# A change to a kernel

A Trainium2 kernel in raw Bass. Each change is traced through the code before it is run; then its result is given, and at the end why.

## The inputs

From the reference program:

~~~python
D_MODEL = 1024
BATCH = 1
SEQ = 256
DEPTH = 2
GRID_W = 64
CTX_LEN = 256
NA_HEADS = 8
NA_HEAD_DIM = 64
NA_WIDTH = NA_HEADS * NA_HEAD_DIM
NA_KR_MAX = 8
NA_KC = 16
SC_WIDTH = D_MODEL - NA_WIDTH
SC_CONV_W = 3
IN_WIDTH = 3 * NA_WIDTH + 3 * SC_WIDTH
CONF_CONV_W = 31
N_EXPERTS = 16
N_GROUPS = 4
EXPERTS_PER_GROUP = N_EXPERTS // N_GROUPS
TOP_K = 2
EXPERT_FF = 512
N_EVEN = (DEPTH + 1) // 2
N_ODD = DEPTH // 2
EPS = 1e-6
kernel_name = "hybrid_natten_shortconv_conformer_grouped_moe_dit"
SPLITS = [NA_WIDTH, 2 * NA_WIDTH, 3 * NA_WIDTH, 3 * NA_WIDTH + SC_WIDTH, 3 * NA_WIDTH + 2 * SC_WIDTH]
_drawn_inputs = setup_inputs
def setup_inputs(seed: int = 0) -> dict:
    key = jax.random.key(seed)
    ks = iter(jax.random.split(key, 32))
    nrm = lambda shape, s: jax.random.normal(next(ks), shape, jnp.float32) * s
    d = D_MODEL
    return {
        "x": nrm((BATCH, SEQ, d), 1.0),
        "c": nrm((BATCH, d), 1.0),
        "ctx": nrm((BATCH, CTX_LEN, d), 1.0),
        "c_ctx": nrm((d,), 1.0),
        "norm1_g": 1.0 + nrm((DEPTH, d), 0.02),
        "norm2_g": 1.0 + nrm((DEPTH, d), 0.02),
        "w_mod": nrm((DEPTH, d, 6 * d), 0.5 * d ** -0.5),
        "b_mod": nrm((DEPTH, 6 * d), 0.02),
        "na_w_in": nrm((N_EVEN, d, IN_WIDTH), d ** -0.5),
        "na_rpb": nrm((N_EVEN, NA_HEADS, 2 * NA_KR_MAX - 1, 2 * NA_KC - 1), 0.02),
        "sc_conv_w": nrm((N_EVEN, SC_CONV_W, SC_WIDTH), SC_CONV_W ** -0.5),
        "ab_w_out": nrm((N_EVEN, d, d), d ** -0.5),
        "cf_pw1_w": nrm((N_ODD, d, 2 * d), d ** -0.5),
        "cf_pw1_b": nrm((N_ODD, 2 * d), 0.02),
        "cf_dw_w": nrm((N_ODD, CONF_CONV_W, d), CONF_CONV_W ** -0.5),
        "cf_dw_b": nrm((N_ODD, d), 0.02),
        "cf_ln_g": 1.0 + nrm((N_ODD, d), 0.02),
        "cf_ln_b": nrm((N_ODD, d), 0.02),
        "cf_pw2_w": nrm((N_ODD, d, d), d ** -0.5),
        "cf_pw2_b": nrm((N_ODD, d), 0.02),
        "router_w": nrm((d, N_EXPERTS), d ** -0.5),
        "router_b": nrm((N_EXPERTS,), 0.01),
        "moe_w1": nrm((DEPTH, N_EXPERTS, d, EXPERT_FF), d ** -0.5),
        "moe_w3": nrm((DEPTH, N_EXPERTS, d, EXPERT_FF), d ** -0.5),
        "moe_w2": nrm((DEPTH, N_EXPERTS, EXPERT_FF, d), EXPERT_FF ** -0.5),
        "final_g": 1.0 + nrm((d,), 0.02),
    }
def setup_inputs(seed=0):
    import zlib
    import numpy as np
    out = dict(_drawn_inputs(seed))
    spreads = {}
    factors = {'na_rpb': 64.0,
     'cf_pw1_b': 5.407,
     'cf_ln_g': 16.992,
     'cf_ln_b': 7.218,
     'cf_pw2_b': 13.894,
     'final_g': 8.093}
    for name, (base, spread) in spreads.items():
        noise = np.random.default_rng([zlib.crc32(name.encode()), seed]).standard_normal(out[name].shape)
        drawn = base * np.exp(spread * noise) if base else spread * noise
        out[name] = __import__('jax').numpy.asarray(drawn.astype(out[name].dtype))
    for name, factor in factors.items():
        out[name] = (out[name] * factor).astype(out[name].dtype)
    return out
~~~

## The kernel

This version passes the check below. Parts that the changes do not touch are left out, as marked.

~~~python
from contextlib import ExitStack
import concourse.bass as bass
from concourse import mybir
F32 = mybir.dt.float32
F32R = mybir.dt.float32r
I32 = mybir.dt.int32
ALU = mybir.AluOpType
ACT = mybir.ActivationFunctionType
AX = mybir.AxisListType
P = 128
D = 1024
KC = D // P
SEQ = 256
CTX = 256
NT = SEQ // P
# ... lines 16 to 25 left out
EXPERTS = 16
GROUPS = 4
PER_GROUP = EXPERTS // GROUPS
FF = 512
FC = FF // P
TILES = GROUPS + 1
LOOPS = (GROUPS, GROUPS - 1)
PICKS = GROUPS - 1 + PER_GROUP
# ... lines 34 to 42 left out
QUAD = 32
QW = D // 4
C_ID, C_TRI, C_ROW = 0, P, 2 * P
C_SLOT = C_ROW + TILES * P
# ... lines 47 to 50 left out
C_STACK = C_OFF + PER_GROUP ** 2
C_TOK = C_STACK + QUAD
C_N = C_TOK + NT
# ... lines 54 to 60 left out
BA, BB, BC, BY, BT, BX = (0, 2), (1, 3), 3, 4, 6, 7
# ... lines 62 to 122 left out
PER = {
# ... lines 124 to 126 left out
    "gathered": (lambda L: 1, lambda L: 4 * L),
    "xg_rounded": (lambda L: 2, lambda L: 8 * L),
    "xg_rest": (lambda L: 2, lambda L: 8 * L),
    "silu_set": (lambda L: PER_GROUP, lambda L: 4 * PER_GROUP * L),
    "hid_set": (lambda L: PER_GROUP, lambda L: 4 * PER_GROUP * L),
    "hid_T": (lambda L: PER_GROUP, lambda L: 4 * PER_GROUP * L),
# ... lines 133 to 147 stand in the diff
class Turn:
    def __init__(self, L, g, sems, spill=None, spill_raw=None, after=None):
        self.L, self.g, self.sems, self.spill, self.spill_raw, self.after = L, g, sems, spill, spill_raw, after or {}
    def wait(self, eng, name, k):
        if name in self.after:
            eng.wait_ge(self.sems[name], self.after[name] + k)
            return
        per, base = (f(self.L) for f in PER[name])
        if self.spill is None:
            eng.wait_ge(self.sems[name], self.g * per + (base + k))
        elif k <= 0:
            eng.wait_ge(self.sems[name], GROUPS * per + base + k)
        else:
            eng.wait_ge(self.spill[name], k)
    def sem(self, name):
        return (self.sems if self.spill is None else self.spill)[name]
    def loaded(self, eng, j):
        u = MOE_U[self.L] + j
        if self.spill is None:
            eng.wait_ge(self.sems["raw_in"][u % RAW], self.g * (16 * W_GROUP // RAW) + 16 * (u // RAW + 1))
        else:
            eng.wait_ge(self.spill_raw[u % RAW], 16 * (j // RAW + 1))
    def loaded_sem(self, j):
        u = MOE_U[self.L] + j
# ... lines 172 to 178 stand in the diff
        def sem(name):
            return stack.enter_context(nc.semaphore(name))
        raw = sb("raw", [P, RAW, UNIT])
        whi = sb("whi", [P, SPL, UNIT], F32R)
        wlo = sb("wlo", [P, SPL, UNIT], F32R)
        xres = sb("xres", [P, NT, D])
# ... lines 185 to 192 left out
        cst = sb("cst", [P, C_N])
# ... lines 194 to 200 left out
        places = sb("places", [P, GROUPS], I32)
# ... lines 202 to 205 left out
        def at(name, shape, kb, dt=F32, base=None):
            n = 4
            for s in shape[1:]:
                n *= s
            where = (arena if base is None else base) + int(kb * 1024)
            assert base is not None or int(kb * 1024) + n <= room, (name, kb, room)
            return nc.alloc_sbuf_tensor_at(name, shape, dt, offset=where)
# ... lines 213 to 239 left out
        htok = at("htok", [P, NT, D], 0)
# ... lines 241 to 246 left out
        yg = at("yg", [P, D], 34)
        yhi = at("yhi", [P, D], 38, F32R)
        ylo = at("ylo", [P, D], 42, F32R)
        pick = at("pick", [P, NT, PICKS * P], 8)
        spread_of = at("spread_of", [P, PER_GROUP, SEQ], 46, F32R)
        spread = at("spread", [P, SEQ], 51, F32R)
# ... lines 253 to 257 left out
        rt = at("rt", [P, 14, NT, EXPERTS], 55)
        junk = at("junk", [P, NT, D], 16)
        pairs = at("pairs", [P, 2, NT * GROUPS, PER_GROUP ** 2], 57.5)
        wsel = at("wsel", [P, 2, NT, PER_GROUP], 59.5)
# ... lines 262 to 267 stand in the diff
                at("yhi3", [P, D], 0, F32R, base=keep_at))
        y_lo = (ylo, at("ylo1", [P, D], 8, F32R, base=mods_at), at("ylo2", [P, D], 16, F32R, base=mods_at),
# ... lines 270 to 287 left out
        ps = stack.enter_context(nc.psum_tensor("ps", [P, 8, HALF], F32))
        ident = cst[:, C_ID:C_ID + P]
# ... lines 290 to 345 left out
        vec = sem("vec")
# ... lines 347 to 351 left out
        y_clear = sem("y_clear")
        gathered = sem("gathered")
# ... lines 354 to 359 stand in the diff
        hid_set = sem("hid_set")
        hid_T = sem("hid_T")
        hidT_rounded = sem("hidT_rounded")
        hidT_rest = sem("hidT_rest")
        y_scaled = sem("y_scaled")
        y_rounded = sem("y_rounded")
        y_rest = sem("y_rest")
        scattered = sem("scattered")
        x_added = sem("x_added")
# ... lines 369 to 384 left out
        spill = {n: sem(f"spill_{n}") for n in SPILL_SEMS}
        spill_raw = [sem(f"spill_raw_in{i}") for i in range(RAW)]
        sems = {"w_rounded": w_rounded, "w_used": w_used, "unit_done": unit_done, "xg_rounded": xg_rounded,
# ... lines 388 to 390 left out
                "gathered": gathered, "picked": sem("picked"), "spread_T": sem("spread_T"),
                "spread_set": sem("wide_spread_set")}
        def spill_turn():
            return Turn(0, GROUPS, sems, spill, spill_raw)
        def wide_turn(i):
            return Turn(1, GROUPS - 1 + i, sems, after={n: v + i * ONE_WIDE[n] for n, v in AFTER_LOOP.items()})
# ... lines 397 to 411 left out
        def _(eng):
# ... lines 413 to 480 left out
            eng.dma_start(xres[:], x[0].rearrange("(t p) d -> p t d", p=P)).then_inc(x_in, 16)
# ... lines 482 to 504 left out
        def _(eng):
# ... lines 506 to 521 left out
            def mod_fill(v, dst):
                eng.wait_ge(mod_out[v % 2], 16 * (v // 2))
                eng.dma_start(dst, mod_scratch[v].partition_broadcast(P)).then_inc(mod_in[v], 16)
# ... lines 525 to 532 left out
            eng.dma_start(bias_scratch, rpbt[:].unsqueeze(1).broadcast_to([HEADS * 7, GRID_W, P])).then_inc(rpb_out, 16)
# ... lines 534 to 544 left out
            for h in range(HEADS):
                eng.wait_ge(bias_in[h], 64)
                full = bias[:, h].rearrange("p t (r c) -> p (t r) c", r=ROWS)
                mask = cst[:, C_MASK:C_MASK + GRID_W].unsqueeze(1).broadcast_to([P, NT * ROWS, GRID_W])
                nc.gpsimd.tensor_tensor(full, full, mask, ALU.add).then_inc(bias_masked, 1)
# ... lines 550 to 557 left out
            mod_move(6)
            def mod_next(v):
                mod_fill(v, mods[:, (v - 6) * D:(v - 5) * D])
# ... lines 561 to 571 stand in the diff
            mod_next(7)
            tokens_out(0)
            eng.wait_ge(places_set, 1)
# ... lines 575 to 581 stand in the diff
            mod_next(8)
            for ch in range(KC):
                eng.wait_ge(gate_set, ch + 1)
# ... lines 585 to 596 left out
            eng.wait_ge(h_set, 4)
            eng.dma_start(mods[:, 0:D], final_g.partition_broadcast(P)).then_inc(final_in, 16)
            tokens_out(1)
# ... lines 600 to 606 stand in the diff
                fetch_rows(1, e - 1)
            eng.wait_ge(rows_of, 16 * 8)
            eng.wait_ge(final_in, 16)
            eng.wait_ge(mod_bias_in, 16 * 5)
        @block.scalar
        def _(eng):
# ... lines 613 to 624 left out
            def norm(n, srcs, dsts, ready=lambda i: None):
                for i, (s, d) in enumerate(zip(srcs, dsts)):
                    ready(i)
                    A.activation(d, s, ACT.Square, accum_out=stat[:, 0, i:i + 1]).then_inc(squares, 1)
                eng.wait_ge(meansq, n)
                A.activation(stat[:, 2, 0:len(srcs)], stat[:, 1, 0:len(srcs)], ACT.Sqrt).then_inc(root, 1)
# ... lines 631 to 638 left out
            eng.dma_start(cst[:], consts).then_inc(consts_in, 16)
# ... lines 640 to 693 left out
            for n in range(4):
                tile_done(eng, 12 + n)
                A.mul(qT[:, n, :], ps[:, n % 4, 0:SEQ], float(DH) ** -0.5).then_inc(proj_taken, 1)
# ... lines 697 to 727 left out
            def gate_copy(tn):
                tn.wait(eng, "spread_T", 1)
                A.copy(gate_of[:], ps[:, BX, GATES:GATES + PER_GROUP]).then_inc(tn.sem("spread_set"), 1)
            def spread_copy(tn, a):
                tn.wait(eng, "spread_T", 2 + a)
                A.copy(spread_of[:, 2 * a:2 * a + 2, :].rearrange("p e n -> p (e n)"), ps[:, BX, :]).then_inc(tn.sem("spread_set"), 1)
            def experts(L):
                table(ACT.Sqrt)
                norm(2 + 2 * L, [xres[:, 0], xres[:, 1]], [junk[:, 0], junk[:, 1]], lambda t: eng.wait_ge(x_mixed, 8 * L + 7 + t))
# ... lines 737 to 744 left out
                A.activation(rt[:, 0].rearrange("p t n -> p (t n)"), ps[:, BX, 0:NT * EXPERTS], ACT.Sigmoid).then_inc(route_act, 1)
# ... lines 746 to 751 left out
                def y_round(tn):
                    tn.wait(eng, "y_scaled", 1)
                    A.copy(yhi[:], yg[:]).then_inc(tn.sem("y_rounded"), 1)
                def y_round_halves(tn):
                    for a in range(2):
                        cut = slice(a * HALF, (a + 1) * HALF)
                        tn.wait(eng, "y_scaled", a + 1)
                        A.copy(yhi[:, cut], yg[:, cut]).then_inc(tn.sem("y_rounded"), 1)
                def xg_copy(done):
                    for a in range(2):
                        A.copy(xghi[:, 4 * a:4 * a + 4, :], ps[:, a, :].rearrange("p (k n) -> p k n", k=4)).then_inc(done, 1)
                def xg_round(g, ahead=0):
# ... lines 764 to 773 stand in the diff
                            if j == HID_T[e] + 6:
                                hidT_round(tn, e)
                        round_turn(tn, j)
                    hidT_round(tn, PER_GROUP - 1)
                    for j in range(W_GROUP, W_GROUP + ahead):
                        round_turn(tn, j)
                    if ahead:
                        xg_round(tn.g, 1)
                def wide_xg_round(tn, i, e):
                    tn.wait(eng, "gathered", e + i)
                    for a in range(2):
                        A.copy((xghi, xg2hi)[e % 2][:, 4 * a:4 * a + 4, :],
                               ps[:, WIDE_XG[e] + a, :].rearrange("p (k n) -> p k n", k=4)).then_inc(tn.sem("xg_rounded"), 1)
                def wide_y_round(tn, e):
                    if e < PER_GROUP - 1:
                        tn.wait(eng, "y_scaled", e + 1)
                        A.copy(y_hi[e][:], yg[:]).then_inc(tn.sem("y_rounded"), 1)
                        return
                    for a in range(2):
                        cut = slice(a * HALF, (a + 1) * HALF)
                        tn.wait(eng, "y_scaled", e + 1 + a)
                        A.copy(y_hi[e][:, cut], yg[:, cut]).then_inc(tn.sem("y_rounded"), 1)
                def wide(i):
# ... lines 797 to 800 left out
                    for j in range(W_GROUP):
# ... lines 802 to 804 left out
                        if j == 8 and i == 0:
                            y_round(Turn(L, GROUPS - 1, sems))
# ... lines 807 to 827 left out
                turn(Turn(L, LOOPS[L] - 1, sems), ahead=0)
                if L == 0:
                    y_round_halves(Turn(L, GROUPS, sems))
                else:
                    xg_round(LOOPS[L])
# ... lines 833 to 835 left out
                with eng.If(over > 0):
                    if L == 0:
                        tn = spill_turn()
                        tn.wait(eng, "gathered", 1)
                        xg_copy(tn.sem("xg_rounded"))
                        turn(tn, 0, 0)
                        y_round(tn)
# ... lines 843 to 845 left out
                    tn.wait(eng, "x_added", 4)
# ... lines 847 to 851 left out
            def round_second(k):
                while second and second[0][1] - SECOND_W < k:
# ... lines 854 to 860 stand in the diff
                    n = 12 + 2 * t + a
                    eng.wait_ge(h_T, n + 1)
# ... lines 863 to 900 left out
            norm(5, [xres[:, 0], xres[:, 1]], [junk[:, 0], junk[:, 1]],
                 lambda t: wide_turn(0).wait(eng, "x_added", 2 + 2 * t))
        @block.vector
        def _(eng):
            V = nc.vector
            own = [0]
            def link(ins):
                own[0] += 1
                ins.then_inc(vec, 1)
                eng.wait_ge(vec, own[0])
# ... lines 911 to 933 left out
            def mean_eps(n, count):
                eng.wait_ge(squares, n)
                V.tensor_scalar(stat[:, 1, 0:count], stat[:, 0, 0:count], 1.0 / D, EPS, ALU.mult, ALU.add).then_inc(meansq, 1)
# ... lines 937 to 941 left out
            def modulated(dst, t, shift):
                V.scalar_tensor_tensor(out=dst[:, t, :], in0=dst[:, t, :], scalar=stat[:, 0, t:t + 1], in1=shift,
                                       op0=ALU.mult, op1=ALU.add).then_inc(h_set, 1)
# ... lines 945 to 964 left out
            for k in range(KC):
                for i in range(2):
                    V.tensor_scalar(xT[i][:, k, :], xT[i][:, k, :], smod[:, KC + k, i:i + 1], smod[:, k, i:i + 1],
                                    ALU.mult, ALU.add).then_inc(early_h, 1)
# ... lines 969 to 1020 left out
            def mix(n, base, gate, tmp, extra=None):
# ... lines 1022 to 1029 left out
                V.tensor_tensor(xres[:, t, cols_], xres[:, t, cols_], tmp[:, n % 2, :], ALU.add).then_inc(x_mixed, 1)
# ... lines 1031 to 1050 left out
            def experts(L):
# ... lines 1052 to 1058 left out
                V.memset(spread[:].bitcast(F32), 0.0).then_inc(y_clear, 1)
                mod_sum((7, 11)[L])
                eng.wait_ge(mod_row, (6, 10)[L])
                V.memset(ps[:, BY:BY + 2, :], 0.0).then_inc(y_clear, 1)
# ... lines 1063 to 1090 left out
                V.tensor_tensor(r(ONE, GROUPS), r(W4, GROUPS), r(EQ, 1).broadcast_to([P, NT, GROUPS]), ALU.is_equal).then_inc(routed, 1)
# ... lines 1092 to 1112 left out
                else:
# ... lines 1114 to 1126 left out
                    link(V.tensor_reduce(r(POS, 1), r(T1, GROUPS), AX.X, ALU.add))
                for t in range(NT):
                    V.tensor_scalar(pick[:, t, 0:slots * P], cst[:, C_ROW:C_ROW + slots * P], rt[:, POS, t, 0:1], None, ALU.is_equal) \
                     .then_inc(pick_set, 1)
                for t in range(NT):
                    V.tensor_scalar(diag[:, t, :], ident, rt[:, POS, t, 0:1], None, ALU.mult).then_inc(pos_diag, 1)
                link(V.tensor_tensor(q0, q0, q1, ALU.max))
                link(V.tensor_reduce(rt[:, T1].rearrange("p t (g e) -> p (t g) e", e=PER_GROUP), by_pair(q0), AX.X, ALU.add))
                link(V.tensor_scalar(r(GSEL), r(T1), 1.5, None, ALU.is_lt))
                one_b = rt[:, ONE, :, 0:GROUPS].unsqueeze(3).broadcast_to([P, NT, GROUPS, PER_GROUP])
                link(V.tensor_tensor(grp(GSEL), grp(GSEL), one_b, ALU.mult))
                link(V.tensor_tensor(r(T1), r(GSEL), sco, ALU.mult))
                link(V.tensor_reduce(r(T2, 1), r(T1), AX.X, ALU.add))
                link(V.reciprocal(r(EQ, 1), r(T2, 1)))
                V.tensor_tensor(r(GATE), r(T1), r(EQ, 1).broadcast_to([P, NT, EXPERTS]), ALU.mult).then_inc(routed, 1)
# ... lines 1142 to 1146 left out
                                    ALU.subtract).then_inc(tn.sem("unit_done"), 1)
                def spill_remainder(tn):
                    for a in range(2):
# ... lines 1150 to 1157 stand in the diff
                    for a in range(2):
                        tn.wait(eng, "y_rounded", a + 1)
                        V.tensor_tensor(ylo[:, cuts[a]], yg[:, cuts[a]], yhi[:, cuts[a]], ALU.subtract).then_inc(tn.sem("y_rest"), 1)
                def xg_remainder(g, ahead=0):
                    for a in range(2):
                        eng.wait_ge(xg_rounded, g * 2 + (8 * L + 1 + a + 2 * ahead))
                        V.tensor_tensor(xglo[:, 4 * a:4 * a + 4, :], ps[:, a, :].rearrange("p (k n) -> p k n", k=4),
# ... lines 1165 to 1170 stand in the diff
                    tn.wait(eng, "y_rounded", 1)
                    V.tensor_tensor(ylo[:], yg[:], yhi[:], ALU.subtract).then_inc(tn.sem("y_rest"), 1)
                def x_add(tn, i, bank=BX):
                    t, half = i // 2, i % 2
                    tn.wait(eng, "scattered", i + 1)
                    dst = xres[:, t, half * HALF:(half + 1) * HALF]
                    V.tensor_tensor(dst, dst, ps[:, bank, :], ALU.add).then_inc(tn.sem("x_added"), 1)
                def set_spread(column):
                    return V.tensor_scalar(spread[:], posB[:], column, None, ALU.is_equal)
                def hid_mul(tn, e):
# ... lines 1181 to 1184 left out
                    elif tn.spill is None:
                        at_ = tn.g * PER_GROUP + e
                        gates = gturn[:].rearrange("p t e -> p (t e)")
                        gate = gates[:, at_:at_ + 1] if isinstance(at_, int) else gates[:, bass.ds(at_, 1)]
# ... lines 1189 to 1196 left out
                def wide_select():
# ... lines 1198 to 1200 left out
                    chosen = RR0[:, 4:8].unsqueeze(1).unsqueeze(3).broadcast_to([P, 2 * NT, GROUPS, PER_GROUP])
                    link(V.tensor_scalar(RR0[:, 4:8], cst[:, C_PRIO:C_PRIO + GROUPS], RR1[:, 1:2], None, ALU.is_equal))
                    link(V.tensor_tensor(each, both, chosen, ALU.mult))
                    V.tensor_reduce(wsel[:].rearrange("p a t e -> p (a t) e"), each.rearrange("p q g e -> p q e g"), AX.X, ALU.add) \
                     .then_inc(sel_set, 1)
                def wide_places():
                    RR0, RR1 = rt[:, RR, 0, :], rt[:, RR, 1, :]
                    eng.wait_ge(sel_set, 1)
                    eng.wait_ge(route_pe, 9)
                    of = ps[:, BX, 0:3 * PER_GROUP]
                    link(V.scalar_tensor_tensor(out=wpos[:], in0=of[:, 0:2 * PER_GROUP].rearrange("p (t e) -> p t e", t=NT), scalar=1.0,
                                                in1=wsel[:, 0], op0=ALU.add, op1=ALU.mult))
# ... lines 1213 to 1216 left out
                def turn(tn, first=HEAD, ahead=HEAD, prepare=False):
                    looped = tn.spill is None
                    for j in range(first, W_GROUP):
                        if prepare and j == 10:
                            wide_select()
                        if prepare and j == WIDE_PREFIX + 8:
                            wide_places()
# ... lines 1224 to 1245 stand in the diff
                        rest_turn(tn, j)
                    if ahead:
# ... lines 1248 to 1250 left out
                def wide_xg_rest(tn, i, e):
                    for a in range(2):
                        tn.wait(eng, "xg_rounded", 2 * (e - 1 + i) + a + 1)
# ... lines 1254 to 1256 left out
                def wide_y_scale(tn, e):
                    tn.wait(eng, "w_used", WIDE_Y[e])
                    tn.wait(eng, "y_rest", e)
                    if e < PER_GROUP - 1:
                        V.tensor_tensor(yg[:].rearrange("p (a n) -> p a n", a=2), ps[:, WIDE_BY[e]:WIDE_BY[e] + 2, :],
                                        g2.rearrange("p (a n) -> p a n", a=2), ALU.mult).then_inc(tn.sem("y_scaled"), 1)
                        return
                    for a in range(2):
                        cut = slice(a * HALF, (a + 1) * HALF)
                        V.tensor_tensor(yg[:, cut], ps[:, WIDE_BY[e] + a, :], g2[:, cut], ALU.mult).then_inc(tn.sem("y_scaled"), 1)
                def wide_y_rest(tn, e):
                    if e < PER_GROUP - 1:
                        tn.wait(eng, "y_rounded", e + 1)
                        V.tensor_tensor(y_lo[e][:], yg[:], y_hi[e][:], ALU.subtract).then_inc(tn.sem("y_rest"), 1)
                        return
                    for a in range(2):
                        cut = slice(a * HALF, (a + 1) * HALF)
                        tn.wait(eng, "y_rounded", e + 1 + a)
                        V.tensor_tensor(y_lo[e][:, cut], yg[:, cut], y_hi[e][:, cut], ALU.subtract).then_inc(tn.sem("y_rest"), 1)
                def wide(i):
# ... lines 1277 to 1279 left out
                        wide_pick(i)
                        wide_xg_rest(tn, i, 0)
# ... lines 1282 to 1289 stand in the diff
                                xg_remainder(GROUPS - 1)
                            if j == 5:
                                y_scale(last)
                            if j == 9:
                                y_remainder(last)
# ... lines 1295 to 1307 left out
                        if i == 0:
                            for k in range(4):
                                if j == SCATTER[k] + 6:
                                    x_add(last, k)
# ... lines 1312 to 1316 left out
                    for k in range(4):
                        x_add(tn, k, LAST_BANKS[k])
                begin = Turn(L, 0, sems)
                for j in range(HEAD):
# ... lines 1321 to 1327 stand in the diff
                link(V.tensor_reduce(gturn[:, 0:LOOPS[L], :], by_slot[:, 0:LOOPS[L], :].rearrange("p t (g e) -> p t e g", e=PER_GROUP), AX.X, ALU.add))
                if L == 0:
                    link(V.tensor_scalar(rt[:, RR, 0, 0:GROUPS], cnt[:, 2 * GROUPS:3 * GROUPS], P + 0.5, None, ALU.is_gt))
                    link(V.tensor_reduce(rt[:, RR, 1, 0:1], rt[:, RR, 0, 0:GROUPS], AX.X, ALU.add))
                    link(V.tensor_tensor(rt[:, RR, 0, 4:8], rt[:, RR, 0, 0:GROUPS], cst[:, C_PRIO:C_PRIO + GROUPS], ALU.mult))
                    link(V.tensor_reduce(rt[:, RR, 1, 1:2], rt[:, RR, 0, 4:8], AX.X, ALU.add))
                    link(V.tensor_scalar(rt[:, RR, 1, 2:3], rt[:, RR, 1, 0:1], float(GROUPS), None, ALU.mult))
                    link(V.tensor_tensor(rt[:, RR, 1, 1:2], rt[:, RR, 1, 2:3], rt[:, RR, 1, 1:2], ALU.subtract))
                    V.tensor_copy(flag[:, 0:2], rt[:, RR, 1, 0:2]).then_inc(flag_set, 1)
                eng.wait_ge(y_clear, 2 * L + 2)
# ... lines 1338 to 1344 stand in the diff
                else:
                    last = Turn(L, GROUPS, sems)
                    y_halves(last)
                    for i in range(4):
                        x_add(last, i, LAST_BANKS[i])
                eng.wait_ge(flag_set, 1 + 2 * L)
                over = eng.value_load(flag[0:1, 0:1], min_val=0, max_val=1)
                with eng.If(over > 0):
                  if L == 1:
                    wide(1)
                    wide_turn(1).wait(eng, "x_added", 4)
                  else:
                    tn = spill_turn()
                    last.wait(eng, "x_added", 4)
                    set_spread(cst[:, C_SLOT + GROUPS:C_SLOT + GROUPS + 1]).then_inc(spread_set, 1)
# ... lines 1360 to 1362 left out
                    y_remainder(tn)
                    for i in range(4):
                        x_add(tn, i, LAST_BANKS[i])
                    tn.wait(eng, "x_added", 4)
# ... lines 1367 to 1371 left out
            def rest_second(k):
                while second and second[0][1] - SECOND_W < k:
# ... lines 1374 to 1383 stand in the diff
            for t in range(NT):
                modulated(fh, t, mods[:, 0:D])
# ... lines 1386 to 1397 left out
            def stack(ch):
# ... lines 1399 to 1401 left out
                one = cst[:, C_STACK:C_STACK + QUAD].unsqueeze(1).unsqueeze(1).broadcast_to(full)
                V.tensor_tensor(dg[:, ch % 2], one, wq[:, SHIFTS * ch:SHIFTS * (ch + 1), :].unsqueeze(3).broadcast_to(full), ALU.mult) \
                 .then_inc(diag_set, 1)
            for j in range(4):
                for m in range(2):
                    ch = 2 * j + m
                    eng.wait_ge(proj_taken, 20 + ch + 1)
                    V.scalar_tensor_tensor(out=uT[:, ch, PAD:PAD + SEQ], in0=ps[:, ch, 0:SEQ],
                                           scalar=cols[:, R_PW1 + ch:R_PW1 + ch + 1], in1=sg[:, ch % 2, :],
                                           op0=ALU.add, op1=ALU.mult).then_inc(gate_set, 1)
# ... lines 1412 to 1420 left out
            V.tensor_scalar(vB[:], vB[:], 0.0, EPS, ALU.max, ALU.add).then_inc(centred, 1)
# ... lines 1422 to 1426 left out
            for q in range(4):
                V.tensor_tensor(cT[:, 2 * q:2 * q + 2, :], cT[:, 2 * q:2 * q + 2, :],
                                vB[:].unsqueeze(1).broadcast_to(wide), ALU.mult).then_inc(centred, 1)
# ... lines 1430 to 1450 left out
            wide_turn(0).wait(eng, "x_added", 4)
# ... lines 1452 to 1455 left out
        def _(eng):
# ... lines 1457 to 1480 left out
            T.transpose(ps[:, 4, 0:R_EARLY], early[:], cst[0:R_EARLY, C_ID:C_ID + R_EARLY]).then_inc(rows_T, 1)
# ... lines 1482 to 1505 left out
            T.transpose(ps[:, 4, 0:R_N - R_EARLY], stage[:], cst[0:R_N - R_EARLY, C_ID:C_ID + R_N - R_EARLY]).then_inc(rows_T, 1)
# ... lines 1507 to 1627 left out
            def experts(L):
# ... lines 1629 to 1646 left out
                tri = cst[:, C_TRI:C_TRI + P]
# ... lines 1648 to 1652 left out
                def gather(tile, done=gathered):
                    for k in range(KC):
                        dst = ps[:, k // 4, (k % 4) * P:(k % 4 + 1) * P]
                        for t in range(NT):
                            sel = pick[:, t, bass.ds(tile * P, P)] if not isinstance(tile, int) else pick[:, t, tile * P:(tile + 1) * P]
                            ins = T.matmul(dst, htok[:, t, k * P:(k + 1) * P], sel, start=(t == 0), stop=(t == NT - 1))
# ... lines 1659 to 1666 left out
                for tile in range(TILES if L == 0 else GROUPS - 1):
                    dst = ps[:, BX, tile * EXPERTS:(tile + 1) * EXPERTS]
# ... lines 1669 to 1677 stand in the diff
                    for k in range(KC):
                        ins = T.transpose(ps[:, b + k // 4, (k % 4) * P:(k % 4 + 1) * P], xrow[:, k * P:(k + 1) * P], ident)
                    return ins
                of = lambda t, e: pick[:, t, (GROUPS - 1 + e) * P:(GROUPS + e) * P]
                def wide_prefix():
                    eng.wait_ge(sel_set, 1)
                    chosen = lambda t: wsel[:, 0, t, :]
                    T.matmul(ps[:, BX, 0:4], tri, chosen(0), start=True, stop=True)
                    T.matmul(ps[:, BX, 4:8], tri, chosen(1), start=True, stop=False)
                    T.matmul(ps[:, BX, 4:8], ones[:], chosen(0), start=False, stop=True)
                    T.matmul(ps[:, BX, 8:12], ones[:], chosen(0), start=True, stop=False)
                    T.matmul(ps[:, BX, 8:12], ones[:], chosen(1), start=False, stop=True).then_inc(route_pe, 1)
                def wide_gates(i):
# ... lines 1691 to 1694 left out
                    for e in range(PER_GROUP):
                        for t in range(NT):
                            ins = T.matmul(ps[:, BX, GATES + e:GATES + e + 1], of(t, e), wsel[:, 1, t, e:e + 1],
                                           start=(t == 0), stop=(t == NT - 1))
                    for e in range(1, PER_GROUP if i == 0 else 0):
                        for t in range(NT):
                            at_ = GATES + PER_GROUP + e
# ... lines 1702 to 1709 left out
                def scatter(tn, i, bank=None, halves=False):
                    t, half = i // 2, i % 2
                    if i == 0:
                        tn.wait(eng, "y_rest", 1)
                    elif halves and i == 1:
                        tn.wait(eng, "y_rest", 2)
                    elif bank is None:
                        tn.wait(eng, "x_added", i)
                    dst = ps[:, BX if bank is None else bank, :]
                    T.matmul(dst, spread[:, t * P:(t + 1) * P], yhi[:, half * HALF:(half + 1) * HALF], start=True, stop=False)
                    T.matmul(dst, spread[:, t * P:(t + 1) * P], ylo[:, half * HALF:(half + 1) * HALF], start=False, stop=True) \
                     .then_inc(tn.sem("scattered"), 1)
# ... lines 1722 to 1727 left out
                def turn(tn, prepare=False, ahead=True):
                    looped = tn.spill is None
                    for j in range(W_GROUP):
                        e, name = order_[j // 4]
                        q = j % 4
                        n = MOE_W[L] + j
# ... lines 1734 to 1747 stand in the diff
                                if looped and ee == PER_GROUP - 1 and ahead:
                                    if prepare:
                                        gather(tn.g + 1)
                                    else:
                                        eng.wait_ge(rows_of, tn.g * 16 + (48 * L + 16))
                                        rows_turned(0).then_inc(gathered, 1)
# ... lines 1754 to 1770 left out
                def wide_gather(tn, e, i):
                    if i == 0:
                        eng.wait_ge(rows_of, 16 * (5 + e))
                        rows_turned(WIDE_XG[e]).then_inc(tn.sem("gathered"), 1)
# ... lines 1775 to 1780 left out
                    ins.then_inc(tn.sem("gathered"), 1)
                def wide_scatter(tn, e):
                    tn.wait(eng, "y_rest", e + 1)
                    for i in range(4):
                        t, half = i // 2, i % 2
                        if e == PER_GROUP - 1 and i == 1:
                            tn.wait(eng, "y_rest", e + 2)
# ... lines 1788 to 1792 left out
                        if e == PER_GROUP - 1:
                            ins.then_inc(tn.sem("scattered"), 1)
                def wide(i):
                    tn = wide_turn(i)
                    last = Turn(L, GROUPS - 1, sems)
                    if i:
                        wide_turn(0).wait(eng, "x_added", 4)
# ... lines 1800 to 1803 left out
                    for j in range(W_GROUP):
# ... lines 1805 to 1813 left out
                        if j == WIDE_SPREAD[0]:
                            if i == 0:
                                last.wait(eng, "x_added", 4)
# ... lines 1817 to 1831 left out
                        if name == "w2":
                            if q == 0:
                                tn.wait(eng, "hidT_rest", e + 1)
                                if e:
                                    tn.wait(eng, "y_scaled", min(e, 2))
# ... lines 1837 to 1854 left out
                if L == 1:
                    turn(Turn(L, LOOPS[L] - 1, sems), prepare=True)
                    wide(0)
                else:
                    turn(Turn(L, LOOPS[L] - 1, sems), ahead=False)
# ... lines 1860 to 1864 left out
                with eng.If(over > 0):
                  if L == 1:
                    wide(1)
                  else:
                    tn = spill_turn()
                    gather(GROUPS, tn.sem("gathered"))
# ... lines 1871 to 1963 left out
SCATTER = [10, 13, 16, 19]
XG_AT = 2
# ... lines 1966 to 1971 stand in the diff
WIDE_Y = [20, 32, 44, 48]
WIDE_BY = [BY, BY, BY, 0]
LAST_BANKS = [2, 3, BX, BT]
# ... lines 1975 to 1979 left out
def tile_ends():
    out, tiles, units = [], 0, 0
    for per, blocks in ((2, 2), (4, 2), (2, 2), (2, 2), (2, 2), (2, 2), (2, 4), (2, 8), (2, 4)):
        for _ in range(blocks):
# ... lines 1984 to 1986 left out
            for i in range(per - 1):
                tiles += 1
                out.append(("proj", tiles))
            out.append(("w_used", units))
    return out
TILE_END = tile_ends()
_INS = ["x", "c", "ctx", "c_ctx", "norm1_g", "norm2_g", "w_mod", "b_mod", "na_w_in", "na_rpb", "sc_conv_w", "ab_w_out",
        "cf_pw1_w", "cf_pw1_b", "cf_dw_w", "cf_dw_b", "cf_ln_g", "cf_ln_b", "cf_pw2_w", "cf_pw2_b", "router_w",
        "router_b", "moe_w1", "moe_w3", "moe_w2", "final_g"]
def shape_constants():
    import numpy as np
    k = np.zeros((P, C_N), np.float32)
    k[:, C_ID:C_ID + P] = np.eye(P)
    k[:, C_TRI:C_TRI + P] = np.triu(np.ones((P, P)), 1)
    k[:, C_ROW:C_ROW + TILES * P] = np.arange(TILES * P)
    k[:, C_SLOT:C_SLOT + TILES] = np.arange(P)[:, None] + P * np.arange(TILES)
    q = np.arange(GRID_W)
    start = np.clip(q - KCOL // 2, 0, GRID_W - KCOL)
    inside = (q[None, :] >= start[:, None]) & (q[None, :] < start[:, None] + KCOL)
# ... lines 2006 to 2012 stand in the diff
    return k
def kernel(**inputs):
    import numpy as np
# ... lines 2016 to 2018 left out
    arrays, args = {}, []
    for name in _INS:
        a = np.ascontiguousarray(inputs[name])
        arrays[f"in_{name}"] = a
        args.append(nc.dram_tensor(f"in_{name}", a.shape, mybir.dt.from_np(a.dtype), kind="ExternalInput").ap())
    arrays["in_consts"] = shape_constants()
    args.append(nc.dram_tensor("in_consts", [P, C_N], F32, kind="ExternalInput").ap())
# ... lines 2026 to 2032 stand in the diff
    return r.results[0]["out_0"]
~~~

## The check

Each version is built for the chip and then run in the instruction-level simulator with its race detector on. The run must end, and the outputs must be finite and agree with the reference within bounds. A version can fail by a data race, a semaphore race, a deadlock, NaN or inf, wrong values, a read of memory that it has not written, or a refusal by the build. The simulator fills memory that was never written with NaN and refuses most reads of bytes that still belong to an earlier tile.

## Change 1, to the kernel above

~~~diff
--- before.py
+++ after.py
@@ -133,15 +133,15 @@
     "hidT_rounded": (lambda L: PER_GROUP, lambda L: 4 * PER_GROUP * L),
     "hidT_rest": (lambda L: PER_GROUP, lambda L: 4 * PER_GROUP * L),
     "y_scaled": (lambda L: 1, lambda L: 6 * L),
-    "y_rounded": (lambda L: 1, lambda L: 6 * L),
-    "y_rest": (lambda L: 1, lambda L: 6 * L),
-    "scattered": (lambda L: 4, lambda L: 20 * L),
-    "x_added": (lambda L: 4, lambda L: 20 * L),
+    "y_rounded": (lambda L: 0, lambda L: 2 * L),
+    "y_rest": (lambda L: 0, lambda L: 2 * L),
+    "scattered": (lambda L: 0, lambda L: 4 * L),
+    "x_added": (lambda L: 0, lambda L: 4 * L),
 }
 SPILL_SEMS = ("gathered", "xg_rounded", "xg_rest", "w_rounded", "w_used", "unit_done", "silu_set", "hid_set", "hid_T", "hidT_rounded", "hidT_rest",
               "y_scaled", "y_rounded", "y_rest", "scattered", "x_added")
 HEAD = 2
-AFTER_LOOP = {"y_scaled": 10, "y_rounded": 10, "y_rest": 10, "scattered": 36, "x_added": 36, "gathered": 8, "xg_rounded": 16,
+AFTER_LOOP = {"y_scaled": 10, "y_rounded": 3, "y_rest": 3, "scattered": 8, "x_added": 8, "gathered": 8, "xg_rounded": 16,
               "xg_rest": 16, "picked": 0, "spread_T": 0, "spread_set": 0}
 ONE_WIDE = {"y_scaled": 5, "y_rounded": 5, "y_rest": 5, "scattered": 4, "x_added": 4, "gathered": 3, "xg_rounded": 6,
             "xg_rest": 6, "picked": NT * PER_GROUP, "spread_T": 3, "spread_set": 3}
@@ -172,7 +172,7 @@
         return (self.sems["raw_in"] if self.spill is None else self.spill_raw)[u % RAW]
 def program(nc, x, c, ctx, c_ctx, norm1_g, norm2_g, w_mod, b_mod, na_w_in, na_rpb, sc_conv_w, ab_w_out,
             cf_pw1_w, cf_pw1_b, cf_dw_w, cf_dw_b, cf_ln_g, cf_ln_b, cf_pw2_w, cf_pw2_b, router_w, router_b,
-            moe_w1, moe_w3, moe_w2, final_g, consts, bias_scratch, mod_scratch, tok_scratch0, tok_scratch1, out):
+            moe_w1, moe_w3, moe_w2, final_g, consts, bias_scratch, mod_scratch, tok_scratch0, tok_scratch1, y_scratch0, y_scratch1, out):
     with ExitStack() as stack:
         def sb(name, shape, dt=F32):
             return stack.enter_context(nc.sbuf_tensor(name, shape, dt))
@@ -262,6 +262,7 @@
         wpos = at("wpos", [P, NT, PER_GROUP], 59.625)
         hTr = at("hTr", [P, KC, SEQ], 60)
         xrow = at("xrow", [P, D], 68)
+        yback = at("yback", [P, NT, D], 60)
         xg2hi = at("xg2hi", [P, KC, P], 60, F32R)
         xg2lo = at("xg2lo", [P, KC, P], 64, F32R)
         y_hi = (yhi, at("yhi1", [P, D], 4, F32R, base=mods_at), at("yhi2", [P, D], 12, F32R, base=mods_at),
@@ -354,6 +355,8 @@
         tok_out = [sem("tok_out0"), sem("tok_out1")]
         places_set = sem("places_set")
         rows_of = sem("rows_of")
+        y_put = sem("y_put")
+        y_back = sem("y_back")
         xg_rounded = sem("xg_rounded")
         xg_rest = sem("xg_rest")
         silu_set = sem("silu_set")
@@ -561,11 +564,26 @@
             tok_scratch = (tok_scratch0, tok_scratch1)
             def tokens_out(L):
                 eng.wait_ge(h_set, 4 * L + 2)
-                eng.dma_start(tok_scratch[L].rearrange("(t p) d -> p t d", p=P), htok[:]).then_inc(tok_out[L], 16)
+                eng.dma_start(tok_scratch[L][0:SEQ].rearrange("(t p) d -> p t d", p=P), htok[:]).then_inc(tok_out[L], 16)
+                eng.wait_ge(y_clear, 2 * L + 1)
+                zeros = spread[:].bitcast(F32)
+                eng.dma_start(tok_scratch[L][SEQ].rearrange("(q n) -> q n", q=4), zeros[0:4, :]).then_inc(y_put, 16)
+                eng.wait_ge(y_put, 80 * L + 16)
+                eng.dma_start(y_scratch[L][0:SEQ].rearrange("(p t) (q n) -> p (t q) n", p=P, q=4),
+                              zeros.unsqueeze(1).broadcast_to([P, NT * D // SEQ, SEQ])).then_inc(y_put, 16)
                 eng.wait_ge(tok_out[L], 16)
             def fetch_rows(L, column):
                 eng.indirect_dma_start(xrow[:], None, tok_scratch[L], bass.IndirectOffsetOnAxis(ap=places[:, column:column + 1], axis=0)) \
                    .then_inc(rows_of, 16)
+            y_scratch = (y_scratch0, y_scratch1)
+            def put_rows(L, tile):
+                eng.wait_ge(y_scaled, 6 * L + tile + 2)
+                eng.wait_ge(y_put, 80 * L + 32 + 16 * tile)
+                eng.indirect_dma_start(y_scratch[L], bass.IndirectOffsetOnAxis(ap=places[:, tile:tile + 1], axis=0), yg[:], None) \
+                   .then_inc(y_put, 16)
+            def rows_back(L):
+                eng.wait_ge(y_put, 80 * L + 32 + 16 * (LOOPS[L] - 1))
+                eng.dma_start(yback[:], y_scratch[L][0:SEQ].rearrange("(t p) d -> p t d", p=P)).then_inc(y_back, 16)
             eng.wait_ge(h_set, 2)
             mod_move(7)
             mod_next(6)
@@ -575,7 +593,11 @@
             for tile in range(1, GROUPS):
                 if tile > 1:
                     eng.wait_ge(gathered, tile)
-                fetch_rows(0, tile - 1)
+                fetch_rows(0, tile)
+                if tile > 1:
+                    put_rows(0, tile - 2)
+            put_rows(0, GROUPS - 2)
+            rows_back(0)
             eng.wait_ge(h_T, 13)
             eng.dma_start(pbB[:], cf_pw2_b[0].partition_broadcast(P)).then_inc(pw2b_in, 16)
             mod_move(8)
@@ -600,7 +622,10 @@
             eng.wait_ge(places_set, 2)
             for tile in range(1, GROUPS - 1):
                 eng.wait_ge(gathered, GROUPS + tile)
-                fetch_rows(1, tile - 1)
+                fetch_rows(1, tile)
+            for tile in range(LOOPS[1] - 1):
+                put_rows(1, tile)
+            rows_back(1)
             eng.wait_ge(places_set, 3)
             for e in range(1, PER_GROUP):
                 eng.wait_ge(gathered, 2 * GROUPS - 1 if e == 1 else 2 * GROUPS + e - 1)
@@ -764,10 +789,7 @@
                     eng.wait_ge(gathered, g + (4 * L + 1 + ahead))
                     xg_copy(xg_rounded)
                 def turn(tn, first=HEAD, ahead=HEAD):
-                    looped = tn.spill is None
                     for j in range(first, W_GROUP):
-                        if j == 8 and looped:
-                            y_round(tn)
                         for e in range(PER_GROUP):
                             if j == W13[e] + 4 + 5:
                                 silu_of(tn, e)
@@ -854,7 +876,7 @@
                     u, n = second.pop(0)
                     round_dense(u, n)
             table(ACT.Sqrt)
-            norm(3, [xres[:, 0], xres[:, 1]], [junk[:, 0], junk[:, 1]], lambda t: eng.wait_ge(x_added, 18 + 2 * t))
+            norm(3, [xres[:, 0], xres[:, 1]], [junk[:, 0], junk[:, 1]], lambda t: eng.wait_ge(x_added, 2 + 2 * t))
             round_second(2)
             for t in range(NT):
                 for a in range(2):
@@ -1150,8 +1172,11 @@
                         tn.wait(eng, "xg_rounded", a + 1)
                         V.tensor_tensor(xglo[:, 4 * a:4 * a + 4, :], ps[:, a, :].rearrange("p (k n) -> p k n", k=4),
                                         xghi[:, 4 * a:4 * a + 4, :], ALU.subtract).then_inc(tn.sem("xg_rest"), 1)
+                def y_free(g):
+                    eng.wait_ge(y_put, g * 16 + (80 * L + 16))
                 def y_halves(tn):
                     tn.wait(eng, "w_used", 0)
+                    y_free(tn.g)
                     cuts = [slice(a * HALF, (a + 1) * HALF) for a in range(2)]
                     for a in range(2):
                         V.tensor_tensor(yg[:, cuts[a]], ps[:, BY + a, :], g2[:, cuts[a]], ALU.mult).then_inc(tn.sem("y_scaled"), 1)
@@ -1165,6 +1190,8 @@
                                         xghi[:, 4 * a:4 * a + 4, :], ALU.subtract).then_inc(xg_rest, 1)
                 def y_scale(tn):
                     tn.wait(eng, "w_used", 0 if tn.spill is None else W_GROUP)
+                    if tn.spill is None:
+                        y_free(tn.g)
                     V.tensor_tensor(yg[:].rearrange("p (a n) -> p a n", a=2), ps[:, BY:BY + 2, :],
                                     g2.rearrange("p (a n) -> p a n", a=2), ALU.mult).then_inc(tn.sem("y_scaled"), 1)
                 def y_remainder(tn):
@@ -1224,22 +1251,17 @@
                         if looped:
                             if j == 5:
                                 y_scale(tn)
-                            if j == 9:
-                                y_remainder(tn)
                         for e in range(PER_GROUP):
                             if j == W13[e] + 8 + 5:
                                 hid_mul(tn, e)
                             if j == HID_T[e] + 6:
                                 hidT_remainder(tn, e)
-                        if looped:
-                            for i in range(4):
-                                if j == SCATTER[i] + 6:
-                                    x_add(tn, i)
-                            if j == SCATTER[3] + 6:
-                                at_ = tn.g + C_SLOT
-                                column = cst[:, at_:at_ + 1] if isinstance(at_, int) else cst[:, bass.ds(at_, 1)]
-                                set_spread(column).then_inc(vec, 1)
-                                own[0] += isinstance(tn.g, int)
+                        if looped and not ahead and j == BACK:
+                            at_ = tn.g + C_SLOT
+                            link(set_spread(cst[:, at_:at_ + 1]))
+                            eng.wait_ge(y_back, 16 * (L + 1))
+                            for t in range(NT):
+                                link(V.tensor_tensor(xres[:, t, :], xres[:, t, :], yback[:, t, :], ALU.add))
                         rest_turn(tn, j)
                     hidT_remainder(tn, PER_GROUP - 1)
                     for j in range(W_GROUP, W_GROUP + ahead):
@@ -1282,8 +1304,10 @@
                     else:
                         tn.wait(eng, "spread_T", 1)
                         V.tensor_copy(gate_of[:], ps[:, BX, GATES:GATES + PER_GROUP]).then_inc(tn.sem("spread_set"), 1)
-                        V.tensor_copy(places[:, 0:PER_GROUP - 1], ps[:, BX, GATES + PER_GROUP + 1:GATES + 2 * PER_GROUP]) \
-                         .then_inc(places_set, 1)
+                        y_free(GROUPS - 1)
+                        numbers = rt[:, T1, 0, 0:PER_GROUP - 1]
+                        link(V.tensor_scalar(numbers, ps[:, BX, GATES + PER_GROUP + 1:GATES + 2 * PER_GROUP], float(SEQ), None, ALU.add))
+                        V.tensor_copy(places[:, 0:PER_GROUP - 1], numbers).then_inc(places_set, 1)
                     for j in range(W_GROUP):
                         if i == 0:
                             if j == XG_AT:
@@ -1321,7 +1345,9 @@
                     rest_turn(begin, j)
                 xg_remainder(0)
                 eng.wait_ge(route_pe, 4 * L + 4)
-                V.tensor_copy(places[:, 0:LOOPS[L] - 1], ps[:, BX, PLACES:PLACES + LOOPS[L] - 1]).then_inc(places_set, 1)
+                numbers = rt[:, T1, 0, 0:GROUPS]
+                link(V.tensor_scalar(numbers[:, 0:LOOPS[L]], ps[:, BX, PLACES:PLACES + LOOPS[L]], float(SEQ), None, ALU.add))
+                V.tensor_copy(places[:, 0:LOOPS[L]], numbers[:, 0:LOOPS[L]]).then_inc(places_set, 1)
                 by_slot = ps[:, BX, 0:slots * EXPERTS].rearrange("p (t n) -> p t n", t=slots)
                 if L == 0:
                     link(V.tensor_reduce(gspill[:], by_slot[:, GROUPS, :].rearrange("p (g e) -> p e g", e=PER_GROUP), AX.X, ALU.add))
@@ -1338,7 +1364,6 @@
                 eng.wait_ge(route_act, 2 * L + 2)
                 with eng.Fori(0, LOOPS[L] - 1) as g:
                     turn(Turn(L, g, sems))
-                own[0] += LOOPS[L] - 1
                 turn(Turn(L, LOOPS[L] - 1, sems), ahead=0, prepare=L == 1)
                 if L == 1:
                     wide(0)
@@ -1374,10 +1399,10 @@
                     u, n = second.pop(0)
                     rest_dense(u, n)
             eng.wait_ge(mod_in[7], 16)
-            eng.wait_ge(x_added, 18)
+            eng.wait_ge(x_added, 2)
             gained(fh, 0, mods[:, D:2 * D])
             mean_eps(8, 2)
-            eng.wait_ge(x_added, 20)
+            eng.wait_ge(x_added, 4)
             gained(fh, 1, mods[:, D:2 * D])
             inv_root(3, 2)
             eng.wait_ge(mod_in[6], 16)
@@ -1669,9 +1694,9 @@
                     for t in range(NT):
                         ins = T.matmul(dst, pick[:, t, tile * P:(tile + 1) * P], rt[:, 10, t, :], start=(t == 0), stop=(t == NT - 1))
                 token_number = lambda t: cst[:, C_TOK + t:C_TOK + t + 1]
-                for tile in range(1, LOOPS[L]):
+                for tile in range(LOOPS[L]):
                     for t in range(NT):
-                        ins = T.matmul(ps[:, BX, PLACES + tile - 1:PLACES + tile], pick[:, t, tile * P:(tile + 1) * P],
+                        ins = T.matmul(ps[:, BX, PLACES + tile:PLACES + tile + 1], pick[:, t, tile * P:(tile + 1) * P],
                                        token_number(t), start=(t == 0), stop=(t == NT - 1))
                 ins.then_inc(route_pe, 1)
                 def rows_turned(b):
@@ -1734,14 +1759,9 @@
                         if looped and j in (0, 2):
                             eng.wait_ge(xg_rest, tn.g * 2 + (8 * L + 1 + j // 2))
                         if prepare and j == WIDE_PREFIX:
-                            tn.wait(eng, "x_added", 4)
                             wide_prefix()
                         if prepare and j == WIDE_PREFIX + 12:
                             wide_gates(0)
-                        if looped:
-                            for i in range(4):
-                                if j == SCATTER[i]:
-                                    scatter(tn, i)
                         for ee in range(PER_GROUP):
                             if j == HID_T[ee]:
                                 transpose_hidden(tn, ee)
@@ -1966,6 +1986,7 @@
 WIDE_PREFIX = 28
 WIDE_SPREAD = [28, 36]
 GATES = 16
+BACK = 36
 PLACES = 96
 WIDE_GATHER = [None, 4, 12, 20]
 WIDE_XG = [0, 2, 0, 2]
@@ -2006,7 +2027,7 @@
     k[:, C_MASK:C_MASK + GRID_W] = np.tile(np.where(inside, 0.0, -1e30), (2, 1))
     k[:, C_PRIO:C_PRIO + GROUPS] = GROUPS - np.arange(GROUPS)
     i, j = np.divmod(np.arange(PER_GROUP ** 2), PER_GROUP)
-    k[:, C_TOK:C_TOK + NT] = np.arange(P)[:, None] + P * np.arange(NT)
+    k[:, C_TOK:C_TOK + NT] = np.arange(P)[:, None] + P * np.arange(NT) - SEQ
     k[:, C_STACK:C_STACK + QUAD] = np.tile(np.eye(QUAD), (P // QUAD, 1))
     k[:, C_LOW:C_LOW + PER_GROUP ** 2] = j < i
     k[:, C_OFF:C_OFF + PER_GROUP ** 2] = np.where(i == j, -1e30, 0.0)
@@ -2026,7 +2047,9 @@
     args.append(nc.dram_tensor("bias_scratch", [HEADS * 7, GRID_W, P], F32, kind="Internal").ap())
     args.append(nc.dram_tensor("mod_scratch", [MODS, D], F32, kind="Internal").ap())
     for L in range(2):
-        args.append(nc.dram_tensor(f"tok_scratch{L}", [SEQ, D], F32, kind="Internal").ap())
+        args.append(nc.dram_tensor(f"tok_scratch{L}", [SEQ + 1, D], F32, kind="Internal").ap())
+    for L in range(2):
+        args.append(nc.dram_tensor(f"y_scratch{L}", [SEQ + 1, D], F32, kind="Internal").ap())
     args.append(nc.dram_tensor("out_0", [1, SEQ, D], F32, kind="ExternalOutput").ap())
     program(nc, *args)
     r = run_bass_kernel_spmd(nc, [arrays], core_ids=[0])
~~~

### Trace

1. The hunks, in order.
   - `PER` and `AFTER_LOOP`: new bases for y_rounded, y_rest, scattered, x_added.
   - Arguments: y_scratch0/1. New tile yback at 60 KiB, 8 KiB. New semaphores y_put, y_back.
   - GpSimd: `tokens_out` writes a zero row 256 and zeros y_scratch; `put_rows` and `rows_back` are added; `fetch_rows` takes column `tile`.
   - Scalar: the loop's `y_round` goes; norm 3 waits x_added 2+2t.
   - Vector: `y_free` is added; the loop's remainder, x_add and spread go; a BACK block comes at j=36; places get +SEQ through `rt[:, T1]`; `own` is no longer corrected.
   - Tensor: places for all tiles; the loop's scatter and the x_added wait before `wide_prefix` go.
   - Constants: C_TOK minus SEQ. DRAM: tok_scratch grows to 257 rows, y_scratch is new.

2. Counts. y_scaled in layer 0: four turns plus two halves = 6. Layer 1: three turns plus `last` = 10, equal to AFTER_LOOP. y_rounded and y_rest: layer 0 gives 2 by halves, layer 1 gives 1, total 3. scattered and x_added: 4 then 4, total 8. The base 2L or 4L with per 0 matches: layer 1's `last.wait(eng, "x_added", 4)` asks 8. The counts agree.

3. y_put, layer 0. Zero row 16, zero fill 32, puts 48, 64, 80. `put_rows(0, tile)` waits 32+16·tile, so one DMA is in flight at a time, and `tokens_out` waits 16 before the second. Layer 1 starts at 80: 96, 112, then two puts, 128 and 144. `rows_back(1)` waits 80+32+32 = 144. Before layer 1 adds to it, `rows_back(0)` has waited for 80. Every threshold is a full multiple reached by a single order.

4. Does yg get overwritten while a put reads it? Turn g scales tile g-1. Turn 1 makes y_scaled 2, which releases put 0. Turn 2 first waits `y_free(2)` = 48, put 0 landed. Turn 3 waits 64. `y_halves` with g=4 waits 80. Layer 1: turn 2 waits 128, put 0; `y_scale(last)` with g=3 waits 144, put 1. The slot is protected each time.

5. Is there a cycle? GpSimd at tile 2 waits gathered 2 (end of turn 0), fetches, then waits y_scaled 2 (turn 1, j=5). Tile 3 waits gathered 3, fetches, then needs y_scaled 3 (turn 2). Put 2 needs y_scaled 4 (turn 3, j=5); Vector waits y_back at j=36 of that turn, after issuing it. Layer 1: gathered 5 and 6 are met by the first gather and the end of turn 0; puts need 8 and 9, from turns 1 and 2. rows_of for turn g is 16g+48L+16, against three fetches in layer 0. `tokens_out` waits y_clear 2L+1, whose memset precedes `mod_sum` on Vector; mod 7 is already issued by GpSimd. The lines before that memset are left out. No cycle appears.

6. Row numbers. The one-hot sum gives token-256 for a filled slot and 0 for an empty one; adding 256 gives the token or row 256. All are small integers, exact in fp32. `places` has four columns, PSUM columns 96 to 99 lie beyond 5·16 = 80. Row 256 of tok_scratch is zeroed, and `eng.wait_ge(y_put, 80 * L + 16)` stands before any fetch. Both DRAM tensors have 257 rows, so index 256 is in bounds. The wide path also adds SEQ.

7. Does the scatter repeat indices? Several empty slots write row 256 of y_scratch. The Trainium skill's DMA page says that a repeated destination row in one scatter keeps one writer's data. Readers take only `y_scratch[L][0:SEQ]`, where real indices are unique, since a token has one position. The repeated row is never read, so its content cannot reach the output. Whether the detector objects inside one DMA is not shown by the lines.

8. Shapes. The zero fill is p=128, (t q)=8, n=256, and the source broadcast is [128, 8, 256]. The zero row is [4,256] on both sides. The source is spread, zeroed by the memset counted in y_clear. Spread is next written at BACK of the last turn; Vector has by then waited for at least 80L+48, past the fill. The DRAM initial write covers rows 0..255, so `rows_back` reads nothing unwritten.

9. yback at 60 to 68 KiB shares bytes with hTr and xg2hi/xg2lo. The routing reads of hTr precede the turns whose y_scaled releases the puts. xg2hi is written by Scalar at wide e=1 after gathered, which needs a fetch after places_set 3. Vector sets that after both linked yback adds. The order closes.

10. places rewritten while a DMA reads it? In `wide(0)` `y_free(GROUPS - 1)` waits 144, so all puts are done; earlier fetches were consumed by rows_of. For layer 1's first write, Vector had waited 80 in `y_halves`. `numbers` is in rt plane T1, linked before the copy. The later uses that show are RR and plane 10; the operands of `wide_select` are left out.

11. Sums. Tiles 0 to 2 return through yback, tile 3 by the last scatter with spread of slot g=3; layer 1 has tiles 0 and 1, then tile 2 with slot g=2. `link(set_spread(...))` completes before the y_rest that Tensor awaits. Vector adds yback before x_add, so norm 3's x_added 2+2t covers both.

12. Removed waits. `wide_prefix` writes BX after sel_set 1, and Vector's routing reads of BX, places included, come before `wide_select` in its queue. In `wide(0)` the scatter into BX waits y_rest 3, after Vector's reads of gates and places there. The loop no longer increments vec, so dropping `own[0] += LOOPS[L] - 1` matches. The spill's y_scale skips `y_free`, but Vector already waited 80 and its own y_rest followed Scalar's reads.

13. Weighing. No fault was found. The riskiest new access is the scatter from yg through repeated dummy indices while Vector rescales; `eng.wait_ge(y_put, g * 16 + (80 * L + 16))` closes the overlap, and the read of rows 0:SEQ avoids the dummy row. Remaining doubt lies in aliases and reads in left-out lines. The forecast is a pass.

Verdict before the run: it passes the check (chance of passing: 80 in 100).

### Result

The version passed the check. It also gave the right result on a Trainium2 chip.

## Why change 1 passed

A near version failed with a semaphore race:

~~~text
SemaphoreRace: DVE (I-4727) waits for semaphore $192 y_put >= 16, which can be met by Pool (I-1984) (incremented it to 16) and also by Pool (I-1985) (incremented it to 32): on hardware the wait may pass after either.
~~~

From that version to this one:

~~~diff
--- before.py
+++ after.py
@@ -568,9 +568,9 @@
                 eng.wait_ge(y_clear, 2 * L + 1)
                 zeros = spread[:].bitcast(F32)
-                eng.dma_start(tok_scratch[L][SEQ].rearrange("(q n) -> q n", q=4), zeros[0:4, :]).then_inc(tok_out[L], 16)
-                for t in range(NT):
-                    eng.dma_start(y_scratch[L][t * P:(t + 1) * P].rearrange("p (q n) -> p q n", q=4),
-                                  zeros.unsqueeze(1).broadcast_to([P, D // SEQ, SEQ])).then_inc(y_put, 16)
-                eng.wait_ge(tok_out[L], 32)
+                eng.dma_start(tok_scratch[L][SEQ].rearrange("(q n) -> q n", q=4), zeros[0:4, :]).then_inc(y_put, 16)
+                eng.wait_ge(y_put, 80 * L + 16)
+                eng.dma_start(y_scratch[L][0:SEQ].rearrange("(p t) (q n) -> p (t q) n", p=P, q=4),
+                              zeros.unsqueeze(1).broadcast_to([P, NT * D // SEQ, SEQ])).then_inc(y_put, 16)
+                eng.wait_ge(tok_out[L], 16)
             def fetch_rows(L, column):
                 eng.indirect_dma_start(xrow[:], None, tok_scratch[L], bass.IndirectOffsetOnAxis(ap=places[:, column:column + 1], axis=0)) \
~~~

The easiest place to break was `y_put` at its first two counts. In layer 0, turn 0, Vector reaches `y_scale`, whose `y_free` waits `g * 16 + (80 * L + 16)` = 16.

In the near version two fills of `y_scratch` were issued back to back, each adding 16 to `y_put`. Either could supply the first 16, and the message names that: DVE waits for `y_put >= 16`, met by I-1984 or I-1985. These are likely the two fills (t = 0 and 1).

Here the zero row of `tok_scratch` makes the first 16. `eng.wait_ge(y_put, 80 * L + 16)` then stands before the single fill, which makes 32. So 16 has one source. Layer 1 repeats this at 96 and 112, after `rows_back(0)` has waited for 80. Each `put_rows` waits `80 * L + 32 + 16 * tile` before adding, so the later thresholds have one source too.

The rule is the message's: a wait must not be satisfiable by different unordered increments. The Trainium skill's DMA page agrees that two DMAs in flight on one semaphore can fill each other's count. In the near version the 16 guarded no earlier put of `yg`, and the puts still waited 32, so chip damage is doubtful and was not run.

The trace in hindsight. Step 3 decided it: one `y_put` DMA in flight at a time, with `tokens_out` waiting 16 before the second. Step 4 began at turn 2 and never listed the Vector waits for 16 and 32 in turns 0 and 1, and 16 is the one the near version's message names. Step 13 put the main risk at overwriting `yg`, not at these counts. The pass settles step 7's doubt about repeated dummy rows under the detector. Steps 9, 10 and 12 lean partly on left-out routing and wide lines.

To carry over. When a change adds several DMAs on one semaphore that another engine waits on at intermediate counts, list every such wait, the first trip included, and check that each DMA the wait does not count starts only after that wait has passed, or after the increments it counts have landed.
